# A change to a kernel

A Trainium2 kernel in raw Bass. Each change is traced through the code before it is run; then its result is given, and at the end why.

## The inputs

From the reference program:

~~~python
D_MODEL = 1024
BATCH = 1
SEQ = 1024
DEPTH = 1
DEC_BATCH = 8
DEC_SEQ = 8
PAST_LEN = 2048
PAGE_SIZE = 128
HEAD_DIM = 64
MIX_WIDTH = D_MODEL
RET_HEADS = MIX_WIDTH // 2 // HEAD_DIM
SWA_HEADS = MIX_WIDTH // 2 // HEAD_DIM
SWA_KV_HEADS = 2
SWA_GROUP = SWA_HEADS // SWA_KV_HEADS
WINDOW = 128
SWA_BLOCK = WINDOW
RET_CHUNK = 128
D_FF = ((8 * D_MODEL // 3 + 127) // 128) * 128
RET_W = RET_HEADS * HEAD_DIM
SWA_W = SWA_HEADS * HEAD_DIM
KV_W = SWA_KV_HEADS * HEAD_DIM
IN_COLS = 4 * RET_W + SWA_W + 2 * KV_W
LN_EPS = 1e-5
GN_EPS = 1e-5
DN_ALPHA = (2.0 * DEPTH) ** 0.25
DN_BETA = (8.0 * DEPTH) ** -0.25
kernel_name = "hymba_retention_swa_sink_macaron_deepnorm_step"
_drawn_inputs = setup_inputs
def setup_inputs(seed: int = 0) -> dict:
    key = jax.random.key(seed)
    ks = jax.random.split(key, 18)
    n = lambda i, shape: jax.random.normal(ks[i], shape, jnp.float32)
    return {
        "x_prompt": n(0, (BATCH, SEQ, D_MODEL)),
        "x_sample": n(1, (DEC_BATCH, DEC_SEQ, D_MODEL)),
        "state_ret": 0.5 * n(2, (DEPTH, DEC_BATCH, RET_HEADS, HEAD_DIM, HEAD_DIM)),
        "cache_swa_k": n(3, (DEPTH, DEC_BATCH, WINDOW, SWA_KV_HEADS, HEAD_DIM)),
        "cache_swa_v": n(4, (DEPTH, DEC_BATCH, WINDOW, SWA_KV_HEADS, HEAD_DIM)),
        "ln_gain": 1.0 + 0.02 * n(5, (DEPTH, 3, D_MODEL)),
        "ln_bias": 0.02 * n(6, (DEPTH, 3, D_MODEL)),
        "w_in": n(7, (DEPTH, D_MODEL, IN_COLS)) * D_MODEL ** -0.5,
        "ret_gn_w": 1.0 + 0.02 * n(8, (DEPTH, RET_W)),
        "swa_sinks": 0.5 * n(9, (DEPTH, SWA_HEADS)),
        "w_out": n(10, (DEPTH, MIX_WIDTH, D_MODEL)) * (MIX_WIDTH ** -0.5 * DN_BETA),
        "ffn1_gate": n(11, (DEPTH, D_MODEL, D_FF)) * D_MODEL ** -0.5,
        "ffn1_up": n(12, (DEPTH, D_MODEL, D_FF)) * D_MODEL ** -0.5,
        "ffn1_down": n(13, (DEPTH, D_FF, D_MODEL)) * (D_FF ** -0.5 * DN_BETA),
        "ffn2_gate": n(14, (DEPTH, D_MODEL, D_FF)) * D_MODEL ** -0.5,
        "ffn2_up": n(15, (DEPTH, D_MODEL, D_FF)) * D_MODEL ** -0.5,
        "ffn2_down": n(16, (DEPTH, D_FF, D_MODEL)) * (D_FF ** -0.5 * DN_BETA),
    }
def setup_inputs(seed=0):
    import zlib
    import numpy as np
    out = dict(_drawn_inputs(seed))
    spreads = {}
    factors = {'ret_gn_w': 8.0, 'swa_sinks': 7.676}
    for name, (base, spread) in spreads.items():
        noise = np.random.default_rng([zlib.crc32(name.encode()), seed]).standard_normal(out[name].shape)
        drawn = base * np.exp(spread * noise) if base else spread * noise
        out[name] = __import__('jax').numpy.asarray(drawn.astype(out[name].dtype))
    for name, factor in factors.items():
        out[name] = (out[name] * factor).astype(out[name].dtype)
    return out
~~~

## The kernel

This version passes the check below. Parts that the changes do not touch are left out, as marked.

~~~python
from contextlib import ExitStack
import numpy as np
import concourse.bass as bass
from concourse import mybir
F32 = mybir.dt.float32
F32R = mybir.dt.float32r
ACT = mybir.ActivationFunctionType
ALU = mybir.AluOpType
AX = mybir.AxisListType
P = 128
D_MODEL = 1024
D_FF = 2816
KT = D_MODEL // P
FT = D_FF // P
SEQ = 1024
DEC_BATCH, DEC_SEQ = 8, 8
DEC = DEC_BATCH * DEC_SEQ
TOK = SEQ + DEC
HEADS, HD = 8, 64
PAIRS = HEADS // 2
KVH = 2
GROUP = HEADS // KVH
WINDOW = 128
BLOCKS = SEQ // P
EPS = 1e-5
ALPHA = 2.0 ** 0.25
QSCALE = HD ** -0.5
MASKED = -1e30
CHUNKS = [(0, 362), (362, 726), (726, TOK)]
CW = max(b - a for a, b in CHUNKS)
RET, SWA = 0, 1
class Core:
    def __init__(self, nc, semaphore, psum):
        self.nc, self.semaphore, self.psum = nc, semaphore, psum
        self.banks = [psum[:, 512 * n:512 * n + 512] for n in range(8)]
class Stage:
    def __init__(self, sync=None, scalar=None, gpsimd=None, tensor=None, vector=None, sync_early=None,
                 sync_x=None, sync_small=None, gpsimd_second=None,
                 second_ready=None, outputs_stored=None, weights_split=None,
                 ready=None,
                 scalar_early=None, gpsimd_early=None, x_ready=None, acc_ready=None,
                 products_done=None, end=None, sync_rows=None, scale=None, wait_x=None, parts=0,
                 added=None, sync_second=None):
        self.sync, self.scalar, self.gpsimd, self.tensor, self.vector = sync, scalar, gpsimd, tensor, vector
        self.sync_x, self.sync_small = sync_x, sync_small
        self.gpsimd_second = gpsimd_second
        self.second_ready, self.outputs_stored = second_ready, outputs_stored
        self.weights_split, self.ready = weights_split, ready
        self.sync_early, self.scalar_early, self.gpsimd_early = sync_early, scalar_early, gpsimd_early
        self.x_ready, self.acc_ready, self.products_done, self.end = x_ready, acc_ready, products_done, end
        self.sync_rows, self.scale, self.wait_x, self.parts = sync_rows, scale, wait_x, parts
        self.added, self.sync_second = added, sync_second
class Layout:
    def __init__(self, nc, at):
        self.nc, self.at = nc, at
    def put(self, name, shape, dtype=F32):
        t = self.nc.alloc_sbuf_tensor_at(name, shape, dtype, offset=self.at)
        self.at += -(-int(np.prod(shape[1:])) * 4 // 32) * 32
        return t
    def put_raw_and_low(self, name, shape):
        at = self.at
        raw = self.put(name + "_raw", shape)
        self.at = at
        return raw, self.put(name + "_low", shape, F32R)
def three_passes(pe, out, weights, moving, first, last):
    (wh, wl), (xh, xl) = weights, moving
    pe.matmul(out, wh, xh, start=first, stop=False)
    pe.matmul(out, wh, xl, start=False, stop=False)
    return pe.matmul(out, wl, xh, start=False, stop=last)
def load_stage(core, x_in, x_tok_in, small_in, small, ones_head, eps, eps_twice, acc, xh, x_raw, xl):
    sem = lambda n: core.semaphore("load_" + n)
    parts = [(c, k0, k1) for c, cuts in ((0, (0, 2, 4, 6, 8)), (1, (0, 8)), (2, (0, 8))) for k0, k1 in zip(cuts, cuts[1:])]
    x_loaded = [sem(f"x_loaded{n}") for n in range(len(parts))]
    small_loaded, hi_done, lo_done, scaled, filled, rows_loaded = map(
        sem, ("small_loaded", "hi_done", "lo_done", "scaled", "filled", "rows_loaded"))
# ... lines 76 to 82 left out
    def sync_rows(sp):
        sp.dma_start(acc[:, 0:BLOCKS, :], x_tok_in[0:SEQ, :].rearrange("(t p) d -> p t d", p=P)).then_inc(rows_loaded, 16)
        sp.dma_start(acc[DEC:P, BLOCKS, :], x_tok_in[SEQ:TOK, :]).then_inc(rows_loaded, 16)
    def gpsimd(pool):
        pool.memset(ones_head[:, :], 0.0).then_inc(filled, 1)
        pool.memset(eps[:, :], EPS).then_inc(filled, 1)
        pool.memset(eps_twice[:, :], 4 * EPS).then_inc(filled, 1)
# ... lines 90 to 94 left out
    def scalar(act, n):
# ... lines 96 to 98 left out
        act.activation(xh[:, k0:k1, a:b], x_raw[:, k0:k1, a:b], ACT.Copy).then_inc(hi_done, 1)
    def vector(dve):
        for n, (c, k0, k1) in enumerate(parts):
            a, b = CHUNKS[c]
            dve.wait_ge(hi_done, n + 1)
            dve.tensor_tensor(xl[:, k0:k1, a:b], x_raw[:, k0:k1, a:b], xh[:, k0:k1, a:b].bitcast(F32),
                              ALU.subtract).then_inc(lo_done, 1)
    def scale(dve):
        dve.wait_ge(rows_loaded, 32)
        dve.tensor_scalar(acc[:, 0:BLOCKS, :], acc[:, 0:BLOCKS, :], 2 * ALPHA, None, ALU.mult).then_inc(scaled, 1)
        dve.tensor_scalar(acc[DEC:P, BLOCKS, :], acc[DEC:P, BLOCKS, :], 2 * ALPHA, None, ALU.mult).then_inc(scaled, 1)
# ... lines 110 to 113 left out
    return Stage(sync_x=sync_x, sync_small=sync_small, sync_rows=sync_rows, gpsimd=gpsimd, scalar=scalar,
                 vector=vector, scale=scale, wait_x=wait_x, parts=len(parts), acc_ready=(scaled, 2))
class FfnBuffers:
    def __init__(self, tag, even, odd, work):
        self.hi, self.raw, self.low = [], [], []
        for s, place in enumerate((even, odd)):
            self.hi.append([place.put(f"{tag}w_hi{s}{j}", [P, KT, P], F32R) for j in range(3)])
            pairs = [place.put_raw_and_low(f"{tag}w{s}{j}", [P, KT, P]) for j in range(3)]
            self.raw.append([raw for raw, _ in pairs])
            self.low.append([low for _, low in pairs])
        self.h_hi = [work.put(f"{tag}h_hi{s}", [P, TOK], F32R) for s in range(2)]
        self.h_lo = [work.put(f"{tag}h_lo{s}", [P, TOK], F32R) for s in range(2)]
        self.silu = work.put(tag + "silu", [P, 3, CW])
        self.h_full = work.put(tag + "h_full", [P, 3, CW])
def ffn_stage(core, tag, buffers, w_in, acc, xh, xl, wait_x, acc_ready, norm, room=None, banks_free=None,
              first_norm=None):
    w_hi, w_raw, w_lo = buffers.hi, buffers.raw, buffers.low
    h_hi, h_lo, silu, h_full = buffers.h_hi, buffers.h_lo, buffers.silu, buffers.h_full
    GATE, UP, DOWN = range(3)
    NC_ = len(CHUNKS)
    DOWNS = 2 * TOKEN_TILES
    sem = lambda n: core.semaphore(tag + n)
    gate_ps, up_ps, down_ps = core.banks[0:4:2], core.banks[1:4:2], core.banks[4:8]
    staged = [sem(f"staged{j}") for j in range(3)]
# ... lines 138 to 143 left out
    down_done, down_free = sem("down_done"), sem("down_free")
    A, B = FT - 2, FT - 1
# ... lines 146 to 163 left out
    def load(sp, f, s, j):
        src = w_in[f, :, j, :] if isinstance(f, int) else w_in[bass.ds(f, 1), :, j, :].rearrange("a p n -> (a p) n")
        sp.dma_start(flat(w_raw[s][j]), src).then_inc(staged[j], 16)
# ... lines 167 to 169 left out
    def sync(sp):
# ... lines 171 to 177 left out
        def next_weights(f, s):
            sp.wait_ge(down_done, DOWNS * (f - 1))
# ... lines 180 to 190 left out
        sp.wait_ge(down_done, DOWNS * (B - 1))
        load(sp, B, 1, DOWN)
    def round_part(act, f, s, j):
        act.wait_ge(staged[j], 16 * f + 16)
        act.activation(flat(w_hi[s][j]), flat(w_raw[s][j]), ACT.Copy).then_inc(down_hi if j == DOWN else gu_hi, 1)
# ... lines 196 to 256 left out
    def split(pool, f, s, j):
        done, rounded, n = (down_split, down_hi, f + 1) if j == DOWN else (gu_split, gu_hi, 2 * f + j + 1)
        pool.wait_ge(rounded, n)
        pool.tensor_tensor(flat(w_lo[s][j]), flat(w_raw[s][j]), flat(w_hi[s][j]).bitcast(F32),
                           ALU.subtract).then_inc(done, 1)
# ... lines 262 to 277 left out
    def tensor(pe):
# ... lines 279 to 296 left out
        def down(f, s):
            pe.wait_ge(down_split, f + 1)
            for t in range(TOKEN_TILES):
# ... lines 300 to 306 left out
                for half in range(2):
                    n, d = 2 * t + half, slice(512 * half, 512 * half + 512)
                    pe.wait_ge(down_free, DOWNS * f + n + 1 + DOWNS - 4)
# ... lines 310 to 313 left out
                    pe.matmul(out, h_hi[s][:, u], lo, start=False, stop=True).then_inc(down_done, 1)
        def last_down(t):
            if t in (0, 2, 5):
                c = chunk_of_tile(t)
                pe.wait_ge(h_lo_done, max(number(A, c), number(B, c)) + 1)
# ... lines 319 to 321 left out
            for half in range(2):
                n, d = 2 * t + half, slice(512 * half, 512 * half + 512)
                pe.wait_ge(down_free, DOWNS * (A + 1) + n + 1 - 4)
# ... lines 325 to 330 left out
                mm.then_inc(down_done, 1)
# ... lines 332 to 345 left out
        gate_up(A, 0, 0)
        down(A - 1, 1)
        gate_up(A, 0, 1)
# ... lines 349 to 352 left out
        gate_up(A, 0, 2)
# ... lines 354 to 367 left out
    def vector(dve):
        def h_chunk(f, s, c):
# ... lines 370 to 375 left out
            dve.tensor_tensor(h_full[:, at, 0:b - a], up_ps[pair_of(f, s, c)][:, 0:b - a],
                              silu[:, at, 0:b - a], ALU.mult).then_inc(pair_free, 1)
        def split_h(f, s, c):
            a, b = CHUNKS[c]
            dve.wait_ge(h_hi_done, number(f, c) + 1)
            dve.tensor_tensor(h_lo[s][:, a:b], h_full[:, buffer_of(f, s, c), 0:b - a],
                              h_hi[s][:, a:b].bitcast(F32), ALU.subtract).then_inc(h_lo_done, 1)
        def h_and_split(f, s, c):
            h_chunk(f, s, c)
            split_h(f, s, c)
        def rows_of(t):
            return slice(DEC, P) if t == BLOCKS else slice(0, P)
        def add_part(f, s, n):
            t, d, r = n // 2, slice(512 * (n % 2), 512 * (n % 2) + 512), rows_of(n // 2)
            dve.wait_ge(down_free, DOWNS * f + n + 1)
            dve.wait_ge(down_done, DOWNS * f + n + 1)
            dve.tensor_tensor(acc[r, t, d], down_ps[(n + 2 * s) % 4][r, :], acc[r, t, d], ALU.add).then_inc(down_free, 1)
        def add_down(f, s, ns=range(DOWNS)):
# ... lines 394 to 401 stand in the diff
            h_and_split(f, s, 0)
            h_and_split(f, s, 1)
            h_chunk(f, s, 2)
            add_down(f - 1, 1 - s, range(3))
            split_h(f, s, 2)
# ... lines 407 to 417 stand in the diff
            first_norm.low(dve, TOKEN_TILES - 1)
        h_and_split(0, 0, 1)
        h_and_split(0, 0, 2)
        dve.wait_ge(*acc_ready)
        dve.sem_inc(down_free, DOWNS)
        tiles(dve, step)
        h_and_split(A, 0, 0)
        add_down(A - 1, 1)
        h_and_split(A, 0, 1)
        h_and_split(B, 1, 0)
        h_and_split(B, 1, 1)
        norm_tile(0)
# ... lines 430 to 449 stand in the diff
                 sync=sync, scalar=scalar, gpsimd=gpsimd, tensor=tensor, vector=vector,
# ... lines 451 to 464 stand in the diff
            self.x_ready = self.lo_done
        if rescale is not None:
            self.rescaled = sem("rescaled")
            self.acc_ready = (self.rescaled, TOKEN_TILES)
        if keep is not None or y_out is not None:
            self.stored = sem("stored")
    def tile(self, t):
        return self.acc[self.part(t), t, :]
    def part(self, t):
        return slice(DEC, P) if t == BLOCKS else slice(0, P)
# ... lines 475 to 508 stand in the diff
        r = self.part(t)
        pe.wait_ge(self.affine, t + 1)
        if t:
            pe.wait_ge(self.lo_done, t)
        w = DEC if t == BLOCKS else P
        for k in range(KT):
            mm = pe.transpose(self.turn_ps[:, P * k:P * k + w], self.acc[r, t, P * k:P * k + P], self.ident[r, r])
        mm.then_inc(self.turned, 1)
    def turned_tile(self, t):
        return self.turn_ps[:, :].rearrange("p (k n) -> p k n", k=KT)[:, :, 0:DEC if t == BLOCKS else P]
    def high(self, act, t):
        if self.xh is None:
            return
        a, b = tile_tokens(t)
        act.wait_ge(self.turned, t + 1)
        act.activation(self.xh[:, :, a:b], self.turned_tile(t), ACT.Copy).then_inc(self.hi_done, 1)
    def low(self, dve, t):
        if self.xh is None:
            return
        a, b = tile_tokens(t)
        dve.wait_ge(self.hi_done, t + 1)
        dve.tensor_tensor(self.xl[:, :, a:b], self.turned_tile(t), self.xh[:, :, a:b].bitcast(F32),
                          ALU.subtract).then_inc(self.lo_done, 1)
        if self.scale is not None:
            dve.wait_ge(self.turned, t + 1)
            dve.tensor_scalar(self.tile(t), self.tile(t), self.scale, None, ALU.mult).then_inc(self.rescaled, 1)
    def keep(self, sp, t):
        sp.wait_ge(self.affine, t + 1)
        sp.dma_start(self.kept_at[t, self.part(t), :], self.tile(t)).then_inc(self.stored, 16)
    def store(self, sp):
        for t in range(TOKEN_TILES):
            a, b = tile_tokens(t)
            sp.wait_ge(self.affine, t + 1)
            sp.dma_start(self.y_out[a:b, :], self.tile(t)).then_inc(self.stored, 16)
        sp.wait_ge(self.stored, 16 * TOKEN_TILES)
TOKEN_TILES = BLOCKS + 1
TILES_OF_CHUNK = (3, 6, TOKEN_TILES)
def project_tile(pe, out, w_hi, w_lo, xh, xl, a, b):
    for k in range(KT):
        d = slice(P * k, P * k + P)
        mm = three_passes(pe, out[:, 0:b - a], (w_hi[:, d], w_lo[:, d]), (xh[:, k, a:b], xl[:, k, a:b]),
# ... lines 550 to 554 left out
def retention_projection_stage(core, at, first_at, w_in, w_small, xh, xl, ident, q_t, k_t, gate_t, k_tok, v_tok,
# ... lines 556 to 558 left out
    m = Layout(core.nc, at)
    k_turn = m.put(tag + "k_turn", [P, TOK])
    v_turn = m.put(tag + "v_turn", [P, TOK])
    first = Layout(core.nc, first_at)
    w_hi, w_raw, w_lo = [], [], []
    for j, place in enumerate((first, first, m, m)):
        w_hi.append(place.put(f"{tag}w_hi{j}", [P, D_MODEL], F32R))
        raw, low = place.put_raw_and_low(f"{tag}w{j}", [P, D_MODEL])
        w_raw.append(raw)
        w_lo.append(low)
        if j == 0:
            tables_at = first.at
    Q, K, V, GATE = range(4)
    TILES = 4 * PAIRS
    FIRST = [(c, j) for c in range(len(CHUNKS)) for j in range(4)]
    sem = lambda n: core.semaphore(tag + n)
    proj_ps, turn_ps = core.banks[4:8], core.banks[0:3]
    staged = [sem(f"staged{j}") for j in range(4)]
    hi_done, lo_done = sem("hi_done"), sem("lo_done")
    proj_done = sem("proj_done")
    proj_free = sem("proj_free")
    turned = sem("turned")
    turn_free = sem("turn_free")
    k_copied = sem("k_copied")
    zeroed = sem("zeroed")
    def sync_early(sp):
        for j in (Q, K):
# ... lines 586 to 593 stand in the diff
            sp.dma_start(w_raw[j][:, :], w_in[bass.ds(4 * t + j, 1), :, :].rearrange("a p n -> (a p) n")).then_inc(staged[j], 16)
        for j in range(4):
            reload(1, j, 3 + len(FIRST) - 4 + j + 1)
        with sp.Fori(2, PAIRS) as t:
            for j in range(4):
                reload(t, j, 3 + 12 * (t - 1) + 3 * j + 3)
    def round_tile(act, t, j):
        act.wait_ge(staged[j], 16 * t + 16)
        act.activation(w_hi[j][:, :], w_raw[j][:, :], ACT.Copy).then_inc(hi_done, 1)
    def scalar_early(act):
        act.sem_inc(proj_free, 4)
        round_tile(act, 0, Q)
        round_tile(act, 0, K)
    def scalar(act):
        def evacuate_chunk(t, j, c, n):
# ... lines 609 to 615 left out
            elif j == V:
# ... lines 617 to 619 left out
            act.activation(out, ps, func).then_inc(proj_free, 1)
        def evacuate(t, j):
# ... lines 622 to 624 left out
            if j == V:
# ... lines 626 to 630 left out
        def step(t, last):
            for j in range(4):
                if not (last and j == GATE):
                    next_tile(t, j)
                evacuate(t, j)
        round_tile(act, 0, V)
        round_tile(act, 0, GATE)
# ... lines 638 to 647 left out
    def split(pool, t, j):
        pool.wait_ge(hi_done, 4 * t + j + 1)
        pool.tensor_tensor(w_lo[j][:, :], w_raw[j][:, :], w_hi[j][:, :].bitcast(F32),
                           ALU.subtract).then_inc(lo_done, 1)
# ... lines 652 to 659 left out
    def gpsimd(pool):
        def copy_k(t, c, filled):
            a, b = CHUNKS[c]
            pool.wait_ge(proj_free, filled)
# ... lines 664 to 680 left out
    def tensor(pe):
        pe.sem_inc(turned, 6)
        pe.sem_inc(proj_done, 3)
        def project_chunk(t, j, c, n):
            a, b = CHUNKS[c]
            pe.wait_ge(proj_free, 12 * t + n + 1)
            project_tile(pe, proj_ps[(n + 2) % 4], w_hi[j], w_lo[j], xh, xl, a, b).then_inc(proj_done, 1)
# ... lines 688 to 691 left out
        def turn(t, src, j):
            pe.wait_ge(proj_free, 4 + (len(FIRST) if isinstance(t, int) else 12 * t + 3 * j + 3))
# ... lines 694 to 718 left out
    def vector(dve):
        dve.sem_inc(turn_free, 3)
        dve.wait_ge(zeroed, 2)
        def step(t):
            for j in (K, V):
                for n, (u0, u1) in enumerate(TURN_BATCHES):
                    dve.wait_ge(turned, 6 + 6 * t + 3 * (j - K) + n + 1)
                    heads = bass.ds(t * P, P)
                    for u in range(u0, u1):
                        rows = P if u < BLOCKS else DEC
# ... lines 729 to 740 left out
    return Stage(sync_early=sync_early, scalar_early=scalar_early, gpsimd_early=gpsimd_early,
                 gpsimd_second=gpsimd_second, weights_split=(proj_done, 3 + 12 * (PAIRS - 1) + 6), end=tables_at,
                 sync_second=sync_second,
                 ready=[(proj_free, 4 + 3 * TILES), (k_copied, 3 + 3 * PAIRS), (turn_free, 3 + 6 * PAIRS)],
                 sync=sync, scalar=scalar, gpsimd=gpsimd, tensor=tensor, vector=vector)
def retention_stage(core, at, tables_at, tables_room, ready, tables, g_chunk, g_dec, state_in, q_t, k_t, k_tok, v_tok, state_out,
# ... lines 747 to 761 left out
    sem = lambda n: core.semaphore(tag + n)
    score_ps, out_ps, kv_ps = [core.banks[4:6], core.banks[6:8]], core.banks[0:2], core.banks[2:4]
    mask_in, decay_in, tables_in, dec_in = map(sem, ("mask_in", "decay_in", "tables_in", "dec_in"))
    scored, masked, q_ready, kv_done, state_done, out_done, out_read, owned, stored, dec_state_done, \
        zeroed = map(sem, ("scored", "masked", "q_ready", "kv_done", "state_done", "out_done",
# ... lines 767 to 772 left out
    def wait_ready(eng):
        for semaphore, value in ready:
            eng.wait_ge(semaphore, value)
# ... lines 776 to 788 left out
    def gpsimd(pool):
        wait_ready(pool)
        pool.wait_ge(decay_in, 16)
        for n in range(LAST + 1):
# ... lines 793 to 798 left out
            pool.tensor_tensor(q_dec[n % 2][:, :, 0:w], q_t[:, :, a:b], decay[:, :, :],
                               ALU.mult).then_inc(q_ready, 1)
            if n >= 1:
                hd = n - 1
                pool.tensor_tensor(
# ... lines 804 to 806 left out
                    ALU.mult).then_inc(owned, 1)
    def tensor(pe):
# ... lines 809 to 853 left out
        for semaphore, value in ready[:2]:
# ... lines 855 to 873 left out
    def vector(dve):
        wait_ready(dve)
        dve.wait_ge(mask_in, 16)
        for n in range(LAST + 1):
# ... lines 878 to 882 left out
            for h in range(2):
# ... lines 884 to 887 left out
                dve.tensor_tensor(probs[n % 2][0:w, h, 0:w * PAIRS], score_ps[n % 2][h][0:w, 0:w * PAIRS],
                                  table, ALU.mult).then_inc(masked, 1)
# ... lines 890 to 894 left out
            for t in range(PAIRS):
# ... lines 896 to 898 left out
                else:
                    dve.wait_ge(state_done, PAIRS * (n - 1) + t + 1)
                    dve.scalar_tensor_tensor(state[n % 2][:, t, :], state[(n - 1) % 2][:, t, :],
                                             g_chunk[:, t:t + 1], kv, ALU.mult, ALU.add).then_inc(state_done, 1)
# ... lines 903 to 918 left out
def group_norm_and_projection_stage(core, at, at_small, at_rstd, gn_sum, gn_spread, ones_head, eps, gn_w, o_t, gate_t,
                                    mix_hi, mix_lo, w_in, xh, xl, ident, q_t, k_t, v_tok, room):
    tag = "gp_"
    K, V = PAIRS, PAIRS + 1
    TILES = PAIRS + 2
# ... lines 924 to 933 left out
    squares = [m.put(f"{tag}squares{i}", [P, PAIRS, CW]) for i in range(2)]
    rstd = Layout(core.nc, at_rstd).put(tag + "rstd", [HEADS, CW])
    sem = lambda n: core.semaphore(tag + n)
    mean_ps, var_ps, spread_ps, ps = core.banks[0:2], core.banks[2], core.banks[3:5], core.banks[5:8]
    turn_ps = core.banks[0:2]
    tables_in, mean_done, centred, squared, var_done, std_done, rstd_done, spread_done, scaled, \
        gated, mix_hi_done = map(sem, (
            "tables_in", "mean_done", "centred", "squared", "var_done", "std_done", "rstd_done",
            "spread_done", "scaled", "gated", "mix_hi_done"))
    staged = [sem(f"staged{s}") for s in range(2)]
    hi_done, lo_done = sem("hi_done"), sem("lo_done")
    proj_done, proj_free = sem("proj_done"), sem("proj_free")
    turned, turn_free, zeroed = sem("turned"), sem("turn_free"), sem("zeroed")
    def sync(sp):
        sp.wait_ge(*room)
        sp.dma_start(stage[:, 0, :], w_in[0]).then_inc(staged[0], 16)
        sp.dma_start(sum_w[:, :, :], gn_sum).then_inc(tables_in, 16)
        sp.dma_start(spread_w[:, :, :], gn_spread).then_inc(tables_in, 16)
        for n in range(1, TILES):
            if n >= 2:
                sp.wait_ge(lo_done, n - 1)
            sp.dma_start(stage[:, n % 2, :], w_in[n]).then_inc(staged[n % 2], 16)
    def tensor(pe):
        def means(c):
            a, b = CHUNKS[c]
            for t in range(PAIRS):
                u = PAIRS * c + t
                if u >= 2:
                    pe.wait_ge(centred, u - 1)
                pe.matmul(mean_ps[u % 2][:, 0:b - a], ones_head[:, :], o_t[:, t, a:b],
                          start=True, stop=True).then_inc(mean_done, 1)
        def variance(c):
            a, b = CHUNKS[c]
            pe.wait_ge(squared, c + 1)
# ... lines 968 to 982 left out
        def project(n):
            pe.wait_ge(lo_done, n + 1)
            for c, (a, b) in enumerate(CHUNKS):
                if n:
                    pe.wait_ge(proj_free, N * (n - 1) + c + 1)
                project_tile(pe, ps[c], w_hi[n % 2], w_lo[n % 2], xh, xl, a, b).then_inc(proj_done, 1)
# ... lines 989 to 1004 left out
        pe.wait_ge(centred, PAIRS * N)
        pe.wait_ge(proj_free, N * TILES)
# ... lines 1007 to 1014 left out
    def vector(dve):
        def centre(c):
            a, b = CHUNKS[c]
            for t in range(PAIRS):
                dve.wait_ge(mean_done, PAIRS * c + t + 1)
                dve.tensor_tensor(o_t[:, t, a:b], o_t[:, t, a:b], mean_ps[(PAIRS * c + t) % 2][:, 0:b - a],
                                  ALU.subtract).then_inc(centred, 1)
        def invert(c):
            a, b = CHUNKS[c]
            dve.wait_ge(std_done, c + 1)
            dve.reciprocal(rstd[:, 0:b - a], rstd[:, 0:b - a]).then_inc(rstd_done, 1)
        def gate(c):
            a, b = CHUNKS[c]
            for t in range(PAIRS):
# ... lines 1029 to 1031 left out
                dve.wait_ge(squared, c + 1)
                dve.scalar_tensor_tensor(o_t[:, t, a:b], o_t[:, t, a:b], gn_w[:, t:t + 1],
                                         spread_ps[u % 2][:, 0:b - a], ALU.mult, ALU.mult).then_inc(scaled, 1)
            for t in range(PAIRS):
                dve.wait_ge(scaled, PAIRS * c + t + 1)
                dve.tensor_tensor(o_t[:, t, a:b], o_t[:, t, a:b], gate_t[:, t, a:b],
                                  ALU.mult).then_inc(gated, 1)
# ... lines 1039 to 1048 left out
        for n, (u0, u1) in enumerate(TURN_BATCHES):
            dve.wait_ge(turned, n + 1)
            for u in range(u0, u1):
                rows = P if u < BLOCKS else DEC
                i = dve.tensor_copy(v_tok[0:rows, u, :], turn_ps[n % 2][0:rows, P * (u - u0):P * (u - u0) + P])
            i.then_inc(turn_free, 1)
    def scalar(act):
        def square(c):
            a, b = CHUNKS[c]
            act.wait_ge(centred, PAIRS * c + PAIRS)
            if c >= 2:
                act.wait_ge(var_done, c - 1)
            act.activation(squares[c % 2][:, :, 0:b - a], o_t[:, :, a:b], ACT.Square).then_inc(squared, 1)
        def deviation(c):
# ... lines 1063 to 1066 left out
            act.activation(rstd[:, 0:b - a], var_ps[0:HEADS, 0:b - a], ACT.Sqrt,
                           bias=eps[0:HEADS, 0:1]).then_inc(std_done, 1)
# ... lines 1069 to 1072 left out
        def round_tile(n):
            act.wait_ge(staged[n % 2], 16 * (n // 2) + 16)
# ... lines 1075 to 1077 left out
        def evacuate(n):
            for c, (a, b) in enumerate(CHUNKS):
                act.wait_ge(proj_done, N * n + c + 1)
                out = q_t[:, n, a:b] if n < PAIRS else k_t[:, a:b] if n == K else v_turn[:, a:b]
                act.activation(out, ps[c][:, 0:b - a], ACT.Copy).then_inc(proj_free, 1)
# ... lines 1083 to 1103 left out
    def gpsimd(pool):
        def split_tile(n):
            pool.wait_ge(hi_done, n + 1)
            pool.tensor_tensor(w_lo[n % 2][:, :], stage[:, n % 2, :], w_hi[n % 2][:, :].bitcast(F32),
                               ALU.subtract).then_inc(lo_done, 1)
# ... lines 1109 to 1124 left out
class OutWeights:
    def __init__(self, core, at, w_out):
        m = Layout(core.nc, at)
        self.hi = [m.put(f"ow_hi{k}", [P, D_MODEL], F32R) for k in range(KT)]
        pairs = [m.put_raw_and_low(f"ow{k}", [P, D_MODEL]) for k in range(KT)]
        self.raw, self.low = [raw for raw, _ in pairs], [low for _, low in pairs]
        self.w_out, self.end = w_out, m.at
        self.staged = [core.semaphore(f"ow_staged{k}") for k in range(KT // 2)]
        self.hi_done, self.lo_done = core.semaphore("ow_hi_done"), core.semaphore("ow_lo_done")
    def load(self, sp, k):
        sp.dma_start(self.raw[k][:, :], self.w_out[P * k:P * k + P, :]).then_inc(self.staged[k // 2], 16)
    def round(self, act, k):
        act.wait_ge(self.staged[k // 2], 32)
        act.activation(self.hi[k][:, :], self.raw[k][:, :], ACT.Copy).then_inc(self.hi_done, 1)
    def split(self, pool, k):
        pool.wait_ge(self.hi_done, k + 1)
        pool.tensor_tensor(self.low[k][:, :], self.raw[k][:, :], self.hi[k][:, :].bitcast(F32),
                           ALU.subtract).then_inc(self.lo_done, 1)
def attention_stage(core, at, at_caches, tables, sinks, sinks_dec, caches, q_t, k_t, v_tok, ident,
# ... lines 1144 to 1146 left out
    SLOTS = 4
    scores = [m.put(f"{tag}scores{i}", [P, GROUP * 2 * P]) for i in range(SLOTS)]
    turned = [[m.put(f"{tag}turned{i}{kb}", [P, GROUP * P]) for kb in range(2)] for i in range(2)]
    stats = [m.put(f"{tag}stats{i}", [P, 6, GROUP]) for i in range(SLOTS)]
    TOP, NEG, SUM, SINK, DEN, INV = range(6)
    mc = Layout(core.nc, at_caches)
    bias = mc.put(tag + "bias", [P, KVH, GROUP, 2 * P])
# ... lines 1154 to 1160 left out
    KEYS = P + DEC
    sem = lambda n: core.semaphore(tag + n)
    score_ps, turn_ps, out_ps = [core.banks[0:2], core.banks[2:4]], core.banks[4:6], core.banks[6:8]
    bias_in = [sem(f"bias_in{h}") for h in range(KVH)]
    tables_in, dec_in, scored, biased, maxed, topped, negated, sink_exped, summed, inverted, \
        normed, turn_done, turn_read, out_done, hi_done, lo_done, stored, q_ordered = map(sem, (
# ... lines 1167 to 1186 left out
    def sync(sp):
        for h in range(KVH):
            sp.dma_start(bias[:, h, :, :], tables["bias"][:, h, :, :]).then_inc(bias_in[h], 16)
# ... lines 1190 to 1206 left out
    def tensor(pe):
        def score(i):
# ... lines 1209 to 1212 left out
            if n == BLOCKS:
                pe.wait_ge(dec_in, 32)
                pe.wait_ge(q_ordered, GROUP)
                for s in range(DEC_BATCH):
                    rows = slice(32 * (s % 4), 32 * (s % 4) + 32)
                    half = KEYS * (s // 4)
# ... lines 1219 to 1277 left out
    def vector(dve):
# ... lines 1279 to 1296 left out
        def top(i):
# ... lines 1298 to 1305 left out
            dve.tensor_scalar(per_group(i, NEG), per_group(i, TOP), -1.0, None, ALU.mult).then_inc(negated, 1)
        def denominator(i):
            dve.wait_ge(sink_exped, i + 1)
            dve.tensor_tensor(per_group(i, DEN), per_group(i, SUM), per_group(i, SINK), ALU.add).then_inc(summed, 1)
            dve.wait_ge(summed, i + 1)
            dve.reciprocal(per_group(i, INV), per_group(i, DEN)).then_inc(inverted, 1)
        def low_part(i):
# ... lines 1313 to 1323 left out
            else:
                dve.tensor_tensor(mix_lo[d, PAIRS:2 * PAIRS, P * n:P * n + P],
                                  out_ps[h][d, :].rearrange("p (t q) -> p t q", t=GROUP),
                                  mix_hi[d, PAIRS:2 * PAIRS, P * n:P * n + P].bitcast(F32),
                                  ALU.subtract).then_inc(lo_done, 1)
# ... lines 1329 to 1336 left out
    def scalar(act):
        def exponentials(i):
# ... lines 1339 to 1341 left out
            for g in range(shape(i)[0]):
                act.activation(s[:, g, :], s[:, g, :], ACT.Exp, bias=stats[i % SLOTS][:, NEG, g:g + 1],
                               accum_out=stats[i % SLOTS][:, SUM, g:g + 1])
            act.activation(per_group(i, SINK), per_group(i, SINK), ACT.Exp).then_inc(sink_exped, 1)
        def read_turned(i):
# ... lines 1347 to 1350 left out
            for kb in range(2):
# ... lines 1352 to 1354 left out
                rows = DEC if n == BLOCKS and kb == 1 else P
# ... lines 1356 to 1389 left out
    def gpsimd(pool):
# ... lines 1391 to 1394 left out
        for i in range(LAST):
            n, h = ITEMS[i]
            groups, k0, k1 = shape(i)
            pool.wait_ge(inverted, i + 1)
            s = scores_of(i)
            pool.tensor_tensor(s, s, per_group(i, INV).unsqueeze(2).to_broadcast([P, groups, k1 - k0]),
                               ALU.mult).then_inc(normed, 1)
            if 1 <= i <= KT:
                out_weights.split(pool, i - 1)
    return Stage(sync=sync, tensor=tensor, vector=vector, scalar=scalar, gpsimd=gpsimd)
def output_projection_stage(core, weights, mix_hi, mix_lo, acc, kept, kept_done, norm):
    tag = "op_"
    sem = lambda n: core.semaphore(tag + n)
    BANKS = 4
# ... lines 1409 to 1411 left out
    proj_done, proj_free = sem("proj_done"), sem("proj_free")
    def sync(sp, n):
        sp.wait_ge(*kept_done)
        if n == len(THIRDS):
            sp.dma_start(acc[DEC:P, BLOCKS, :], kept[BLOCKS, DEC:P, :]).then_inc(x_loaded[n], 16)
        else:
            t0, t1 = THIRDS[n]
            sp.dma_start(acc[:, t0:t1, :], kept[t0:t1, :, :].rearrange("t p d -> p t d")).then_inc(x_loaded[n], 16)
    def scalar(act):
        for t in range(TOKEN_TILES):
# ... lines 1422 to 1424 left out
    def gpsimd(pool):
        for t in range(BLOCKS):
            norm.gain(pool, t)
    def tensor(pe):
        pe.wait_ge(weights.lo_done, KT)
        for t in range(TOKEN_TILES):
            u = slice(TOK - P, TOK) if t == BLOCKS else slice(P * t, P * t + P)
            for half in range(2):
                n, d = 2 * t + half, slice(512 * half, 512 * half + 512)
                pe.wait_ge(proj_free, n + 1)
                out = ps[n % BANKS]
                for k in range(KT):
                    pe.matmul(out, mix_hi[:, k, u], weights.hi[k][:, d], start=k == 0, stop=False)
                    pe.matmul(out, mix_lo[:, k, u], weights.hi[k][:, d], start=False, stop=False)
                    mm = pe.matmul(out, mix_hi[:, k, u], weights.low[k][:, d], start=False, stop=k == KT - 1)
                mm.then_inc(proj_done, 1)
            if t >= 2:
                norm.turn(pe, t - 2)
    def vector(dve):
        dve.sem_inc(proj_free, BANKS)
        for t in range(TOKEN_TILES):
            r = norm.part(t)
            if t in (0, 3, 6, BLOCKS):
                dve.wait_ge(x_loaded[(t + 1) // 3], 16)
            for half in range(2):
# ... lines 1450 to 1464 stand in the diff
SMALL = {}
for _name, _width in (("gn_w", PAIRS), ("g_chunk", PAIRS),
                      ("g_dec", PAIRS), ("sinks", HEADS), ("sinks_dec", KVH), ("k_decay", HEADS),
                      ("k_decay_dec", HEADS), ("ident", P)):
    _at = sum(s.stop - s.start for s in SMALL.values())
    SMALL[_name] = slice(_at, _at + _width)
SMALL_W = SMALL["ident"].stop
def decoder_layer_kernel(nc, i, o):
    with ExitStack() as ctx:
        core = Core(
            nc=nc, semaphore=lambda name: ctx.enter_context(nc.semaphore(name)),
            psum=ctx.enter_context(nc.psum_tensor("bank", [P, 8 * 512], F32)))
        decoder_layer(core, i, o)
def one_stage_block(nc, stage):
# ... lines 1479 to 1484 left out
def decoder_layer(core, i, o):
    nc = core.nc
    base = Layout(nc, -(-nc.sbuf_base // 32) * 32)
    x_at = base.at
    xh = base.put("x_hi", [P, KT, TOK], F32R)
    x_raw, xl = base.put_raw_and_low("x", [P, KT, TOK])
    small = base.put("small", [P, SMALL_W + 2])
    ones_head = base.put("ones_head", [P, P])
    eps, eps_twice = small[:, SMALL_W:SMALL_W + 1], small[:, SMALL_W + 1:SMALL_W + 2]
    part = lambda name: small[:, SMALL[name]]
    ident = part("ident")
    mixer_at = base.at
    acc = base.put("acc", [P, TOKEN_TILES, D_MODEL])
    free = base.at
    kept = nc.dram_tensor("kept_rows", (TOKEN_TILES, P, D_MODEL), F32, kind="Internal").ap()
    m = Layout(nc, mixer_at)
# ... lines 1501 to 1503 left out
    m = Layout(nc, free)
    ret_k = m.put("ret_k", [P, PAIRS, TOK])
    ret_k_tok = m.put("ret_k_tok", [P, TOKEN_TILES, HEADS * HD])
    ret_v_tok = m.put("ret_v_tok", [P, TOKEN_TILES, HEADS * HD])
    ret_at = m.at
    m = Layout(nc, free)
    mix_hi = m.put("mix_hi", [P, KT, TOK], F32R)
    mix_lo = m.put("mix_lo", [P, KT, TOK], F32R)
    mix_end = m.at
    att_q = Layout(nc, free + 4 * PAIRS * TOK).put("att_q", [P, PAIRS, TOK])
    mix_lo_att_at = free + 3 * 4 * PAIRS * TOK
    m = Layout(nc, mix_end)
    att_k = m.put("att_k", [P, TOK])
    att_v_tok = m.put("att_v_tok", [P, TOKEN_TILES, P])
    att_end = m.at
    padded = lambda n: -(-4 * n // 32) * 32
# ... lines 1520 to 1541 stand in the diff
                                          ret_gate, ret_k_tok, ret_v_tok, norm1, ffn1.products_done, ffn1.added)
    retention = retention_stage(core, ret_at, ret_proj.end, ret_proj.weights_split, ret_proj.ready, i, part("g_chunk"),
                                part("g_dec"), i["state"], ret_q, ret_k, ret_k_tok, ret_v_tok,
                                o["state_prompt"], o["state_dec"])
    with nc.Block() as block:
        @block.sync
        def _(sp):
            load.sync_x(sp, 0)
            ffn1.sync_early(sp)
            for n in range(1, load.parts):
                load.sync_x(sp, n)
            load.sync_small(sp)
            load.sync_rows(sp)
            norm1.load_rows(sp, i["ln_rows"][0])
            ret_proj.sync_early(sp)
            ffn1.sync(sp)
            for t in range(5):
                norm1.keep(sp, t)
            ret_proj.sync_second(sp)
            for t in range(5, TOKEN_TILES):
                norm1.keep(sp, t)
# ... lines 1563 to 1584 left out
        def _(dve):
            load.vector(dve)
            load.scale(dve)
            ffn1.vector(dve)
            ret_proj.vector(dve)
            retention.vector(dve)
        @block.tensor
        def _(pe):
            ffn1.tensor(pe)
            ret_proj.tensor(pe)
            retention.tensor(pe)
    one_stage_block(nc, group_norm_and_projection_stage(
        core, att_end, mix_lo_att_at, gates_end, i["gn_sum"], i["gn_spread"], ones_head, eps, part("gn_w"), ret_q, ret_gate,
        mix_hi, mix_lo, i["w_att"], xh, xl, ident, att_q, att_k, att_v_tok, retention.outputs_stored))
# ... lines 1599 to 1608 stand in the diff
    ffn2 = ffn_stage(core, "f2_", ffn2_buffers, i["ffn2"], acc, xh2, xl2, wait_x2, norm2.acc_ready, norm3,
                     room=out_proj.products_done, banks_free=out_proj.added, first_norm=norm2)
    with nc.Block() as block:
        @block.sync
        def _(sp):
            out_proj.sync(sp, 0)
            norm2.load_rows(sp, i["ln_rows"][1])
            out_proj.sync(sp, 1)
            out_proj.sync(sp, 2)
            out_proj.sync(sp, 3)
            ffn2.sync_early(sp)
            ffn2.sync(sp)
            norm3.load_rows(sp, i["ln_rows"][2])
            norm3.store(sp)
        @block.gpsimd
        def _(pool):
# ... lines 1625 to 1627 left out
            norm3.gain(pool, 7)
# ... lines 1629 to 1641 left out
def shape_constants():
# ... lines 1643 to 1651 left out
    def rows(a):
# ... lines 1653 to 1660 left out
    bias = np.where((back >= 0) & (back <= WINDOW), -slopes.reshape(KVH, GROUP, 1, 1) * back, MASKED)
# ... lines 1662 to 1665 left out
        for half in range(2):
# ... lines 1667 to 1770 left out
~~~

## The check

Each version is built for the chip and then run in the instruction-level simulator with its race detector on. The run must end, and the outputs must be finite and agree with the reference within bounds. A version can fail by a data race, a semaphore race, a deadlock, NaN or inf, wrong values, a read of memory that it has not written, or a refusal by the build. The simulator fills memory that was never written with NaN and refuses most reads of bytes that still belong to an earlier tile. The race detector takes semaphore waits and drains, with what follows from them, as order. Queue order serves between TensorE's matmuls and transposes, except in the row-tile case below; on another engine it does not order a compute instruction's write after an earlier compute instruction's read, whatever the distance. It also counts as data races, when nothing orders them, two engines on one PSUM bank and 32-partition quadrant, reads included; two matmuls from different row tiles of one tiling mode into one bank and quadrant; and two Pool instructions in which different Q7 cores both read or both write the same 16 partitions, the cores being counted from each operand's start partition. A wait on an engine's compute instruction covers its earlier compute instructions. Most reads of SBUF or PSUM bytes last written under another tensor's name are refused, padding included.

## Change 1, to the kernel above

~~~diff
--- before.py
+++ after.py
@@ -394,8 +394,13 @@
             for n in ns:
                 add_part(f, s, n)
         def add_last(t):
-            for n in (2 * t, 2 * t + 1):
-                add_part(A, 0, n)
+            r = rows_of(t)
+            for half in range(2):
+                n, d = 2 * t + half, slice(512 * half, 512 * half + 512)
+                dve.wait_ge(down_done, DOWNS * A + n + 1)
+                dve.wait_ge(down_free, DOWNS * A + n + 1)
+                dve.scalar_tensor_tensor(acc[r, t, d], down_ps[n % 4][r, :], 1.0, acc[r, t, d], ALU.mult, ALU.add,
+                                         accum_out=norm.row_sum(t, half)).then_inc(down_free, 1)
         def added(t):
             return down_free, DOWNS * (A + 1) + 2 * t + 2
         def step(f, s):
@@ -407,11 +412,12 @@
             add_down(f - 1, 1 - s, range(3, DOWNS))
         def norm_tile(t):
             add_last(t)
-            norm.statistics(dve, t, added(t))
+            norm.mean(dve, t, added(t))
+            if 3 <= t < TOKEN_TILES - 1:
+                norm.low(dve, t - 3)
             if t:
+                norm.invert(dve, t - 1)
                 norm.shift(dve, t - 1)
-            norm.invert(dve, t)
-            norm.centre(dve, t)
         h_and_split(0, 0, 0)
         if first_norm:
             first_norm.low(dve, TOKEN_TILES - 2)
@@ -430,20 +436,14 @@
         norm_tile(1)
         h_and_split(A, 0, 2)
         norm_tile(2)
-        norm.low(dve, 0)
         norm_tile(3)
-        norm.low(dve, 1)
         norm_tile(4)
         h_and_split(B, 1, 2)
-        norm.low(dve, 2)
-        norm_tile(5)
-        norm.low(dve, 3)
-        norm_tile(6)
-        norm.low(dve, 4)
-        norm_tile(7)
-        norm_tile(8)
-        norm.gain(dve, 8)
-        norm.shift(dve, 8)
+        for t in range(5, TOKEN_TILES):
+            norm_tile(t)
+        norm.invert(dve, TOKEN_TILES - 1)
+        norm.centre_and_gain(dve, TOKEN_TILES - 1)
+        norm.shift(dve, TOKEN_TILES - 1)
         for t in range(5, TOKEN_TILES):
             norm.low(dve, t)
     return Stage(sync_early=sync_early, scalar_early=scalar_early, gpsimd_early=gpsimd_early,
@@ -451,14 +451,15 @@
                  products_done=(down_done, DOWNS * (A + 1)),
                  added=lambda n: (down_free, DOWNS * (A + 1) + n))
 class Norm:
-    def __init__(self, core, tag, eps, acc, rows, stats, ident, turn_ps, xh=None, xl=None, keep=None,
+    def __init__(self, core, tag, eps, acc, rows, stats, squares, ident, turn_ps, xh=None, xl=None, keep=None,
                  rescale=None, y_out=None):
         self.eps, self.acc, self.rows, self.stats, self.ident = eps, acc, rows, stats, ident
+        self.squares = squares
         self.turn_ps, self.xh, self.xl = turn_ps, xh, xl
         self.kept_at, self.scale, self.y_out = keep, rescale, y_out
         sem = lambda n: core.semaphore(tag + n)
-        self.rows_loaded, self.counted, self.aggregated, self.deviated, self.inverted = map(
-            sem, ("rows_loaded", "counted", "aggregated", "deviated", "inverted"))
+        self.rows_loaded, self.averaged, self.squared, self.deviated, self.inverted = map(
+            sem, ("rows_loaded", "averaged", "squared", "deviated", "inverted"))
         self.centred, self.gained, self.affine = map(sem, ("centred", "gained", "affine"))
         if xh is not None:
             self.turned, self.hi_done, self.lo_done = map(sem, ("turned", "hi_done", "lo_done"))
@@ -475,34 +476,43 @@
     def load_rows(self, sp, src):
         sp.dma_start(self.rows[:, 0, :], src[0]).then_inc(self.rows_loaded, 16)
         sp.dma_start(self.rows[:, 1, :], src[1]).then_inc(self.rows_loaded, 16)
-    def statistics(self, dve, t, ready):
+    def row_sum(self, t, half):
+        return self.stats[self.part(t), t, half:half + 1]
+    def mean(self, dve, t, summed):
         r = self.part(t)
-        dve.wait_ge(*ready)
-        for h in range(2):
-            dve.bn_stats(self.stats[r, t, 6 * h:6 * h + 6], self.acc[r, t, 512 * h:512 * h + 512]).then_inc(self.counted, 1)
-        dve.wait_ge(self.counted, 2 * t + 2)
-        dve.bn_aggr(self.stats[r, t, 12:14], self.stats[r, t, 0:12]).then_inc(self.aggregated, 1)
+        dve.wait_ge(*summed)
+        dve.tensor_scalar(self.stats[r, t, 2:3], self.row_sum(t, 0), self.row_sum(t, 1), -1.0 / D_MODEL,
+                          ALU.add, ALU.mult).then_inc(self.averaged, 1)
     def deviation(self, act, t):
         r = self.part(t)
-        act.wait_ge(self.aggregated, t + 1)
-        act.activation(self.stats[r, t, 14:15], self.stats[r, t, 13:14], ACT.Sqrt,
-                       bias=self.eps[r, 0:1]).then_inc(self.deviated, 1)
+        act.wait_ge(self.averaged, t + 1)
+        act.activation(self.squares[r, :], self.tile(t), ACT.Square, bias=self.stats[r, t, 2:3],
+                       accum_out=self.stats[r, t, 3:4]).then_inc(self.squared, 1)
+        act.wait_ge(self.squared, t + 1)
+        if t < BLOCKS:
+            act.activation(self.tile(t), self.tile(t), ACT.Identity, bias=self.stats[r, t, 2:3]).then_inc(self.centred, 1)
+        act.activation(self.stats[r, t, 4:5], self.stats[r, t, 3:4], ACT.Sqrt, bias=self.eps[r, 0:1],
+                       scale=1.0 / D_MODEL).then_inc(self.deviated, 1)
+    def gain(self, pool, t):
+        pool.wait_ge(self.rows_loaded, 32)
+        pool.wait_ge(self.centred, t + 1)
+        pool.tensor_tensor(self.tile(t), self.tile(t), self.rows[:, 0, :], ALU.mult).then_inc(self.gained, 1)
+    def centre_and_gain(self, dve, t):
+        r = self.part(t)
+        dve.wait_ge(self.rows_loaded, 32)
+        dve.wait_ge(self.squared, t + 1)
+        dve.scalar_tensor_tensor(self.tile(t), self.tile(t), self.stats[r, t, 2:3], self.rows[r, 0, :],
+                                 ALU.add, ALU.mult).then_inc(self.gained, 1)
     def invert(self, dve, t):
         r = self.part(t)
         dve.wait_ge(self.deviated, t + 1)
-        dve.reciprocal(self.stats[r, t, 15:16], self.stats[r, t, 14:15]).then_inc(self.inverted, 1)
-    def centre(self, dve, t):
+        dve.reciprocal(self.stats[r, t, 5:6], self.stats[r, t, 4:5]).then_inc(self.inverted, 1)
+    def shift(self, dve, t):
         r = self.part(t)
         dve.wait_ge(self.inverted, t + 1)
-        dve.tensor_scalar(self.tile(t), self.tile(t), self.stats[r, t, 12:13], self.stats[r, t, 15:16],
-                          ALU.subtract, ALU.mult).then_inc(self.centred, 1)
-    def gain(self, eng, t):
-        eng.wait_ge(self.rows_loaded, 32)
-        eng.wait_ge(self.centred, t + 1)
-        eng.tensor_tensor(self.tile(t), self.tile(t), self.rows[self.part(t), 0, :], ALU.mult).then_inc(self.gained, 1)
-    def shift(self, dve, t):
         dve.wait_ge(self.gained, t + 1)
-        dve.tensor_tensor(self.tile(t), self.tile(t), self.rows[self.part(t), 1, :], ALU.add).then_inc(self.affine, 1)
+        dve.scalar_tensor_tensor(self.tile(t), self.tile(t), self.stats[r, t, 5:6], self.rows[r, 1, :],
+                                 ALU.mult, ALU.add).then_inc(self.affine, 1)
     def turn(self, pe, t):
         if self.xh is None:
             return
@@ -586,8 +596,9 @@
             sp.dma_start(w_raw[j][:, :], w_in[j]).then_inc(staged[j], 16)
     def sync_second(sp):
         sp.wait_ge(*room)
-        for j in (V, GATE):
-            sp.dma_start(w_raw[j][:, :], w_in[j]).then_inc(staged[j], 16)
+        sp.dma_start(w_raw[V][:, :], w_in[V]).then_inc(staged[V], 16)
+        sp.wait_ge(norm.squared, TOKEN_TILES)
+        sp.dma_start(w_raw[GATE][:, :], w_in[GATE]).then_inc(staged[GATE], 16)
     def sync(sp):
         def reload(t, j, used):
             sp.wait_ge(proj_done, used)
@@ -1450,15 +1461,16 @@
                 n, d = 2 * t + half, slice(512 * half, 512 * half + 512)
                 dve.wait_ge(proj_done, n + 1)
                 dve.scalar_tensor_tensor(acc[r, t, d], acc[r, t, d], ALPHA, ps[n % BANKS][r, :],
-                                         ALU.mult, ALU.add).then_inc(proj_free, 1)
-            norm.statistics(dve, t, (proj_free, BANKS + 2 * t + 2))
+                                         ALU.mult, ALU.add, accum_out=norm.row_sum(t, half)).then_inc(proj_free, 1)
+            norm.mean(dve, t, (proj_free, BANKS + 2 * t + 2))
+            if t >= 3:
+                norm.low(dve, t - 3)
             if t:
+                norm.invert(dve, t - 1)
                 norm.shift(dve, t - 1)
-            norm.invert(dve, t)
-            norm.centre(dve, t)
-            if t >= 2:
-                norm.low(dve, t - 2)
-        norm.gain(dve, TOKEN_TILES - 1)
+        norm.low(dve, TOKEN_TILES - 3)
+        norm.invert(dve, TOKEN_TILES - 1)
+        norm.centre_and_gain(dve, TOKEN_TILES - 1)
         norm.shift(dve, TOKEN_TILES - 1)
     return Stage(sync=sync, scalar=scalar, gpsimd=gpsimd, tensor=tensor, vector=vector,
                  products_done=(proj_done, 2 * TOKEN_TILES), added=(proj_free, BANKS + 2 * TOKEN_TILES))
@@ -1520,22 +1532,24 @@
     slots_at = ret_at + 2 * padded(TOK) + 4 * padded(D_MODEL)
     weights = Layout(nc, free)
     ffn1_buffers = FfnBuffers("f1_", weights, weights, weights)
+    squares1 = weights.put("n1_squares", [P, D_MODEL])
     m = Layout(nc, max(slots_at, weights.at))
     rows1 = m.put("n1_rows", [P, 2, D_MODEL])
-    stats1 = m.put("n1_stats", [P, TOKEN_TILES, 16])
+    stats1 = m.put("n1_stats", [P, TOKEN_TILES, 6])
     first_at = m.at
     out_weights = OutWeights(core, x_at, i["w_out"])
     even = Layout(nc, mix_end)
     rows2 = even.put("n2_rows", [P, 2, D_MODEL])
-    stats2 = even.put("n2_stats", [P, TOKEN_TILES, 16])
-    stats3 = even.put("n3_stats", [P, TOKEN_TILES, 16])
+    stats2 = even.put("n2_stats", [P, TOKEN_TILES, 6])
+    stats3 = even.put("n3_stats", [P, TOKEN_TILES, 6])
+    squares2 = Layout(nc, out_weights.end).put("n2_squares", [P, D_MODEL])
     odd = Layout(nc, x_at)
     ffn2_buffers = FfnBuffers("f2_", even, odd, odd)
     m = Layout(nc, free)
     xh2 = m.put("x2_hi", [P, KT, TOK], F32R)
     xl2 = m.put("x2_lo", [P, KT, TOK], F32R)
     load = load_stage(core, i["x"], i["x_rows"], i["small"], small, ones_head, eps, eps_twice, acc, xh, x_raw, xl)
-    norm1 = Norm(core, "n1_", eps_twice, acc, rows1, stats1, ident, core.psum[:, 1024:2048], xh, xl, keep=kept)
+    norm1 = Norm(core, "n1_", eps_twice, acc, rows1, stats1, squares1, ident, core.psum[:, 1024:2048], xh, xl, keep=kept)
     ffn1 = ffn_stage(core, "f1_", ffn1_buffers, i["ffn1"], acc, xh, xl, load.wait_x, load.acc_ready, norm1)
     ret_proj = retention_projection_stage(core, ret_at, first_at, i["w_ret"],
                                           (part("k_decay"), part("k_decay_dec")), xh, xl, ident, ret_q, ret_k,
@@ -1599,10 +1613,10 @@
     one_stage_block(nc, attention_stage(core, att_end, mixer_at, i, part("sinks"), part("sinks_dec"),
                                         {"k": i["k_cache"], "v": i["v_cache"]}, att_q, att_k, att_v_tok, ident,
                                         mix_hi, mix_lo, o, out_weights))
-    norm2 = Norm(core, "n2_", eps, acc, rows2, stats2, ident, core.psum[:, 3072:4096], xh2, xl2, rescale=2 * ALPHA)
+    norm2 = Norm(core, "n2_", eps, acc, rows2, stats2, squares2, ident, core.psum[:, 3072:4096], xh2, xl2, rescale=2 * ALPHA)
     out_proj = output_projection_stage(core, out_weights, mix_hi, mix_lo, acc, kept,
                                        (norm1.stored, 16 * TOKEN_TILES), norm2)
-    norm3 = Norm(core, "n3_", eps_twice, acc, rows2, stats3, ident, None, y_out=o["y"])
+    norm3 = Norm(core, "n3_", eps_twice, acc, rows2, stats3, squares2, ident, None, y_out=o["y"])
     def wait_x2(pe, c, k):
         if k == 0:
             pe.wait_ge(norm2.x_ready, TILES_OF_CHUNK[c])
~~~

### Trace

1. The hunks in order.
 - `add_last`: per half, one `scalar_tensor_tensor` with `accum_out=norm.row_sum(t, half)`, bank `down_ps[n % 4]`, `down_free`.
 - `norm_tile`: `mean(t)`, `low(t-3)` for t = 3..7, then `invert` and `shift` of t-1.
 - Tail of `ffn_stage.vector`: the loose `low` calls are folded in; `centre_and_gain` for tile 8.
 - `Norm.__init__`: `squares`, semaphores `averaged` and `squared`.
 - `Norm` methods: stats columns 0..5; centring moves to ScalarE.
 - `sync_second`: the GATE load waits for `norm.squared` at 9.
 - Output projection: `accum_out`; `low` one iteration later.
 - `decoder_layer`: `squares1`, `squares2`, stats width 6.
 - `norm2`, `norm3`: both take `squares2`.

2. `add_last`, t = 0: n = 0, 1 wait for `down_done` 18·20+n+1, then `down_free` 361+n. The order of these two waits does not matter. The old `add_part(A, 0, n)` used bank (n+0)%4, the same as `down_ps[n % 4]`. `down_free` still rises once per half. The value is 1.0·psum + acc, unchanged. One input is PSUM and one SBUF, so the rule in the Trainium skill's PSUM page of at most one tensor input from PSUM holds. For t = 8 every operand starts at partition 64, stats included.

3. Is the row sum ready for `mean`? `dve.wait_ge(*summed)` waits for 18·21+2t+2, reached by the second half's instruction, and a wait covers the accumulator write of both halves. `mean` computes (s0+s1)·(-1/1024) = -mean into column 2. Columns 0 and 1 have no other writer. The sum is of the instruction's output over 512 columns, with ADD as the last operation.

4. `deviation` on ScalarE. `averaged` t+1 orders acc and column 2. Square(x - mean) goes to `squares` with its sum in column 3. `act.wait_ge(self.squared, t + 1)` then orders the in-place Identity after the Square's read, the Sqrt after column 3, and the next tile's Square after this write of `squares`. Sqrt gives sqrt(sum/1024 + eps), the same standard deviation. Each tile's stats columns are written once before they are read.

5. Does the gain see centred data? `gain` waits for `centred` t+1, raised by ScalarE for t = 0..7 only. Tile 8 goes through `centre_and_gain`, which waits for `squared` 9; that wait also carries `averaged`, so the VectorE write of column 2 is ordered through ScalarE. `gained` gets 8 increments from Pool and the ninth from VectorE. Could `shift(7)` meet the ninth instead of the eighth? `shift(7)` stands in `norm_tile(8)`, ahead of `centre_and_gain(8)` in VectorE's stream, so no. `shift` waits for both `inverted` and `gained`; the result is centred·gain·inv + bias, equal to the old expression.

6. The space for `squares1`, in bytes from `free`. `FfnBuffers` takes 24576 + 24576 for the weights, 4·4352 = 17408 for h, and 2·4384 = 8768 for silu and h_full: 75328. So `squares1` is 75328..79424. `ret_at` is 17408 + 2·18432 = 54272. After k_turn and v_turn: 62976; V hi to 67072, V raw to 71168; GATE hi to 75264, GATE raw to 79360. GATE raw overlaps `squares1`; V raw does not. `slots_at` is 79360, the max is 79424, so `rows1` starts after the scratch. `first_at` becomes 79424+8192+224 = 87840, below the old 88128, so nothing grows.

7. Is GATE's load ordered after the last Square? `sp.wait_ge(norm.squared, TOKEN_TILES)` is met by the ninth Square, the last write to `squares1`. The signature lines naming the parameter are left out; the call passes `norm1`. Can this wait stall for ever? SP reaches it after `keep(4)`. The ninth Square needs `mean(8)`, which depends on PE, ScalarE, Pool and VectorE in ffn1, none of which waits in the printed lines for `keep(5)` or for the V and GATE loads. ScalarE's `round_tile(act, 0, V)` belongs to `ret_proj.scalar`; its order against ffn1 is left out but should follow it as on the other engines printed.

8. `squares2` lies at `out_weights.end` = x_at + 16·4096 = x_at+65536, ending at x_at+69632. `xh` and the raw/low pair take 2·34816 = 69632, so it stops exactly where `small` begins. The odd ffn2 buffers end at x_at + 24576 + 17408 + 8768 = 50752, clear of it. `squares2` is never read. Between norm2's last Square and norm3's first, ScalarE has itself waited for norm2's `squared`. No later read of the `xl` name occurs in printed code. The even buffers move down 704 bytes with their neighbours.

9. Does moving `low` later deadlock? Output projection: PE runs projection t, then `turn(t-2)`, which waits for `lo_done` t-2. At t = 3, `turn(1)` needs `low(0)`, now in VectorE iteration 3 after `mean(3)`; projection 3 is already done. At t = 8, `turn(6)` needs `low(5)`, in iteration 8. Then `low(6)` follows, giving 0..6; ffn2 does 7 and 8. Projection t+1 needs banks freed in iteration t-1. `invert(t-1)` needs only `deviation(t-1)`. ScalarE's three lines are left out, but either order of `deviation(t)` and `high(t-2)` works here: `high(t-2)` needs affine from iteration t-1 and `lo_done` t-2, from `low(t-3)` right after `mean(t)`.

10. The same in ffn1. `low` calls: 0..4 in tiles 3..7, then 5..8: all nine in order. Formerly `low(0)` preceded `norm_tile(3)`; now it follows `add_last(3)`, which needs `last_down(3)`. If PE issued `turn(1)` before `last_down(3)`, there would be a cycle; with `turn(t-2)` after `last_down(t)` there is none. Lines 354 to 367 are left out. `shift(t-1)` still stands in `norm_tile(t)`, so affine arrives at the same tile as before. `h_and_split(B, 1, 2)` keeps its place after `low(1)` and before `low(2)`, so the order against the turn banks 2 and 3 is kept. norm3 has no `xh`, so its `low` returns at once.

11. Operands of the other new calls: `tensor_scalar` with a pointer scalar and an immediate is the form the old `centre` used with pointers; the inputs of `shift` and `centre_and_gain` share a start quadrant, 0 or 64. Removed waits on `counted` and `aggregated` went with the instructions they guarded.

12. Weighing: no fault follows from printed lines. The riskiest new access is ScalarE's write of `squares1` under GATE's staging bytes, closed by `sp.wait_ge(norm.squared, TOKEN_TILES)`. The remaining doubt is a deadlock through the unseen PE and ScalarE order in ffn1. The forecast is that it passes.

Verdict before the run: it passes the check (chance of passing: 79 in 100).

### Result

The version passed the check. It also gave the right result on a Trainium2 chip.

## Why change 1 passed

A near version read memory that it had not written, or went out of bounds:

~~~text
RuntimeError: Attempt to read data for sbuf tensor n1_rows_89 (id: 46) accessed memory that's potentially conflicting with
  - n1_squares_91 (line 57, 
~~~

From that version to this one:

~~~diff
--- before.py
+++ after.py
@@ -1533,8 +1533,8 @@
     weights = Layout(nc, free)
     ffn1_buffers = FfnBuffers("f1_", weights, weights, weights)
+    squares1 = weights.put("n1_squares", [P, D_MODEL])
     m = Layout(nc, max(slots_at, weights.at))
     rows1 = m.put("n1_rows", [P, 2, D_MODEL])
     stats1 = m.put("n1_stats", [P, TOKEN_TILES, 6])
-    squares1 = weights.put("n1_squares", [P, D_MODEL])
     first_at = m.at
     out_weights = OutWeights(core, x_at, i["w_out"])
~~~

The riskiest point is where the new scratch lies. `Layout.put` only advances `at`, so two layouts stay apart only if one starts at or past the other's final `at`.

From `free`, `FfnBuffers` ends at 75328 and `slots_at` is 79360. The 4096-byte `n1_squares` therefore takes 75328 to 79424, 64 bytes past `slots_at`. In this version `squares1 = weights.put(...)` runs before `m = Layout(nc, max(slots_at, weights.at))`, so the max is 79424 and `rows1` starts where the scratch ends.

In the near version the same put comes after the max. `weights.at` is still 75328 then, so `rows1` starts at 79360, and the last 16 floats of `n1_squares` lie on the first 16 of `n1_rows`. ScalarE's Square writes them under the scratch name. `gain`, and `centre_and_gain` for tile 8, then read `rows[..., 0, :]`. The message names exactly these two tensors. The deciding rule is the stated check: most reads of bytes last written under another tensor's name are refused. The printed part of the message does not name the reading instruction; it is likely a gain.

The scratch also overlaps GATE's raw staging, 75264 to 79360. There `sp.wait_ge(norm.squared, TOKEN_TILES)` orders the load after the ninth Square.

The trace in hindsight. The forecast was right. Step 6 decided it: it formed the byte total, put `squares1` at 75328 to 79424, and saw that the max becomes 79424 so that `rows1` starts behind it. That is the very place where the near version fails by 64 bytes. Recounted, 75328, 79360, 87840 and the old 88128 all hold, as do 69632 and 704 in step 8. 

Step 12 ranked the GATE staging as the riskiest access rather than the `rows1` border; both are closed in the steps. Steps 7, 9 and 10 leaned on left-out ScalarE and PE lines. The pass settles the open deadlock doubt of step 10 for the simulator, and the chip run gave the right result.

To carry over. When a change puts a new buffer into one bump layout and another layout starts at a max over that layout's `at`, add up the bytes and check that the put runs before the max is taken.
